# A change to a kernel

A Trainium2 kernel in raw Bass. Each change is traced through the code before it is run; then its result is given, and at the end why.

## The inputs

From the reference program:

~~~python
D_MODEL = 1024
BATCH = 1
SEQ = 1024
DEPTH = 1
DEC_BATCH = 8
DEC_SEQ = 8
PAST_LEN = 8192
PAGE_SIZE = 128
POOL_WINDOWS = (2, 4, 8, 16)
POOL_GROUPS = len(POOL_WINDOWS)
POOL_GROUP_DIM = D_MODEL // 8
POOL_WIDTH = POOL_GROUPS * POOL_GROUP_DIM
POOL_HIST = max(POOL_WINDOWS) - 1
ML_HEADS = 4
ML_WIDTH = D_MODEL
ML_HEAD_DIM = ML_WIDTH // ML_HEADS
ML_CHUNK = 64
M_INIT = -1e30
D_FF = ((8 * D_MODEL + 3 * 256 - 1) // (3 * 256)) * 256
EPS = 1e-6
IN_WIDTHS = (POOL_WIDTH, ML_WIDTH, ML_WIDTH, ML_WIDTH, ML_WIDTH, ML_HEADS, ML_HEADS, D_MODEL, D_MODEL)
N_IN = sum(IN_WIDTHS)
IN_SPLITS = tuple(sum(IN_WIDTHS[:i + 1]) for i in range(len(IN_WIDTHS) - 1))
kernel_name = "hybrid_pool_mlstm_adaln_decode_step"
_drawn_inputs = setup_inputs
def setup_inputs(seed: int = 0) -> dict:
    key = jax.random.key(seed)
    ks = jax.random.split(key, 32)
    nrm = lambda i, shape, s=1.0: jax.random.normal(ks[i], shape, jnp.float32) * s
    D, H, DK = D_MODEL, ML_HEADS, ML_HEAD_DIM
    return {
        "x_prompt": nrm(0, (BATCH, SEQ, D)),
        "x_sample": nrm(1, (DEC_BATCH, DEC_SEQ, D)),
        "c_prompt": nrm(2, (BATCH, D)),
        "c_sample": nrm(3, (DEC_BATCH, D)),
        "state_pool": nrm(4, (DEPTH, DEC_BATCH, POOL_HIST, POOL_WIDTH)),
        "state_mlstm_c": nrm(5, (DEPTH, DEC_BATCH, H, DK, DK), 0.5),
        "state_mlstm_n": nrm(6, (DEPTH, DEC_BATCH, H, DK), 0.5),
        "state_mlstm_m": nrm(7, (DEPTH, DEC_BATCH, H)),
        "g_mix": 1.0 + nrm(8, (DEPTH, D), 0.02),
        "g_ffn": 1.0 + nrm(9, (DEPTH, D), 0.02),
        "g_final": 1.0 + nrm(10, (D,), 0.02),
        "w_ada": nrm(11, (DEPTH, D, 6 * D), 0.5 * D ** -0.5),
        "b_ada": nrm(12, (DEPTH, 6 * D), 0.02),
        "w_in": nrm(13, (DEPTH, D, N_IN), D ** -0.5),
        "b_igate": nrm(14, (DEPTH, H), 0.1),
        "b_fgate": jnp.linspace(3.0, 6.0, H, dtype=jnp.float32)[None, :] + nrm(15, (DEPTH, H), 0.1),
        "w_pool": nrm(16, (DEPTH, POOL_GROUPS, POOL_GROUP_DIM, POOL_GROUP_DIM), POOL_GROUP_DIM ** -0.5),
        "s_pool": 0.5 + nrm(17, (DEPTH, POOL_WIDTH), 0.1),
        "g_head": 1.0 + nrm(18, (DEPTH, ML_WIDTH), 0.02),
        "w_branch_pool": nrm(19, (DEPTH, POOL_WIDTH, D), POOL_WIDTH ** -0.5),
        "w_branch_mlstm": nrm(20, (DEPTH, ML_WIDTH, D), ML_WIDTH ** -0.5),
        "w_out": nrm(21, (DEPTH, D, D), D ** -0.5),
        "w_gate_up": nrm(22, (DEPTH, D, 2 * D_FF), D ** -0.5),
        "w_down": nrm(23, (DEPTH, D_FF, D), D_FF ** -0.5),
    }
def setup_inputs(seed=0):
    import zlib
    import numpy as np
    out = dict(_drawn_inputs(seed))
    spreads = {}
    factors = {'g_ffn': 8.0, 'g_final': 8.604, 's_pool': 3.757, 'g_head': 27.84}
    for name, (base, spread) in spreads.items():
        noise = np.random.default_rng([zlib.crc32(name.encode()), seed]).standard_normal(out[name].shape)
        drawn = base * np.exp(spread * noise) if base else spread * noise
        out[name] = __import__('jax').numpy.asarray(drawn.astype(out[name].dtype))
    for name, factor in factors.items():
        out[name] = (out[name] * factor).astype(out[name].dtype)
    return out
~~~

## The kernel

This version passes the check below. Parts that the changes do not touch are left out, as marked.

~~~python
from contextlib import ExitStack
import concourse.bass as bass
from concourse import mybir
F32 = mybir.dt.float32
F32R = mybir.dt.float32r
ALU = mybir.AluOpType
ACT = mybir.ActivationFunctionType
ds = bass.ds
P = 128
D = 1024
KT = D // P
SEQ = 1024
NB, NT = 8, 8
SMP = NB * NT
T = SEQ + SMP
TT = 9
CH = ((0, 384), (384, 768), (768, T))
GRP = 1 + NB
PW = 512
PG = PW // P
HIST = 15
H = 4
HD = 256
CK = 128
NCK = SEQ // CK
HC = H * NCK
GL = CK + NT
# ... lines 28 to 33 stand in the diff
NA = 6 * KT
V_MIX, V_FFN, V_FIN, V_HEAD, V_POOL, V_ADA = 0, 8, 16, 24, 32, 36
NV = V_ADA + NA
SH1, SC1, GT1, SH2, SC2, GT2 = (KT * j for j in range(6))
Z_U, Z_Q, Z_K, Z_V, Z_O, Z_GP, Z_GM, Z_X, Z_D = 0, 4, 12, 20, 28, 36, 44, 52, 60
GATE_COL = PW + 4 * D
U_L1, U_L2, U_BP, U_BM, U_OUT, U_FFN = 1, 29, 53, 57, 65, 73
T_SS, T_GATE, T_L1, T_L2, T_YP, T_BP, T_BM, T_OUT, T_N2, T_FFN = 8, 9, 10, 38, 62, 66, 74, 82, 90, 91
# ... lines 42 to 74 left out
def trunk(nc, x_prompt, x_sample, c_prompt, c_sample, state_pool, state_c, state_n, state_m,
# ... lines 76 to 84 left out
    top = ExitStack()
    with top:
        top.enter_context(nc.allow_non_contiguous_dma(reason="single columns of gates, stabilisers and normalisers"))
        def sem(name):
            return top.enter_context(nc.semaphore(name))
        def sb(stack, name, shape, dt=F32):
            return stack.enter_context(nc.sbuf_tensor(name, shape, dt))
        ident = sb(top, "ident", [P, P])
        ones = sb(top, "ones", [P, P])
        vec = sb(top, "vec", [P, NV])
# ... lines 95 to 97 left out
        epsc = sb(top, "epsc", [P, 1])
# ... lines 99 to 101 left out
        act_hi = sb(top, "act_hi", [P, KT, T], F32R)
        act_lo = sb(top, "act_lo", [P, KT, T], F32R)
# ... lines 104 to 122 left out
        h32 = stage
# ... lines 124 to 132 left out
        gates = sb(gtab, "gates", [8, T])
        tab = {n: sb(gtab, "tab_" + n, [HC, GL]) for n in
               ("ig", "fg", "abs", "exp", "ln", "lf", "b", "r", "cm", "g", "negg", "mt", "winter", "emt", "wend", "wend16")}
        zeros = sb(gtab, "zeros", [HC, GL])
        ngend = sb(gtab, "ngend", [HC, 2])
        rows2 = sb(gtab, "rows2", [1, 2, HC])
        mnext = sb(gtab, "mnext", [1, HC])
        mprow = sb(gtab, "mprow", [1, HC])
# ... lines 141 to 146 stand in the diff
        neggb = sb(mls, "neggb", [P, 2, H, CK])
        mask = sb(mls, "mask", [P, CK])
        cur = sb(mls, "cur", [P, 2, 5, H])
        vext = sb(mls, "vext", [P, H, E1])
        wexp = sb(mls, "wexp", [P, 2, H, CK])
        pT = sb(mls, "pT", [P, H, CK])
        kw = sb(mls, "kw", [P, H, HD])
        hs = sb(mls, "hs", [P, H, E1])
        hn = sb(mls, "hn", [P, H, E1])
        hf = sb(mls, "hf", [P, H, HD])
        sm = sb(mls, "sm", [P, 8, H])
        mls.close()
        smp = ExitStack()
        kb = sb(smp, "kb", [SMP, NB, HD])
        hsS = sb(smp, "hsS", [SMP, E1])
        oin = sb(smp, "oin", [P, 2, T])
        qkvs = sb(smp, "qkvs", [P, 2, 6, SMP])
        qm = sb(smp, "qm", [P, NB, 2, SMP])
        argS = sb(smp, "argS", [SMP, 2, SMP])
        wexpS = sb(smp, "wexpS", [SMP, 2, SMP])
        pTS = sb(smp, "pTS", [SMP, SMP])
        ks = sb(smp, "ks", [SMP, HD])
        vs = sb(smp, "vs", [SMP, E1])
        hnS = sb(smp, "hnS", [SMP, E1])
        hfS = sb(smp, "hfS", [SMP, HD])
        curD = sb(smp, "curD", [P, 2, NB])
        curC = sb(smp, "curC", [SMP, 2, 4])
        wmask = sb(smp, "wmask", [SMP, 2, NB])
# ... lines 175 to 186 stand in the diff
        dT = sb(grp, "dT", [P, 2, T])
        yp32 = sb(grp, "yp32", [P, T])
        grp.close()
        cs.append(sb(smp, "cs1", [P, NB, 2, E1]))
        smp.close()
        YP0 = KT - PG
        sq = sb(top, "sq", [P, T])
        ssq = sb(top, "ssq", [P, T])
        ffn = ExitStack()
        a_hi = sb(ffn, "a_hi", [P, 2, T], F32R)
        a_lo = sb(ffn, "a_lo", [P, 2, T], F32R)
        a32 = sb(ffn, "a32", [P, 2, T])
        sil = sb(ffn, "sil", [P, T])
# ... lines 200 to 202 left out
        dense = top.enter_context(nc.psum_tensor("dense", [P, 6, 512], F32))
        misc = top.enter_context(nc.psum_tensor("misc", [P, 2, 512], F32))
        def pair(name):
            return [sem(name + "0"), sem(name + "1")]
        consts_ready = sem("consts_ready")
        c_in = sem("c_in")
        small_in, nrow_in, ulast_in, wpool_in = sem("small_in"), sem("nrow_in"), sem("ulast_in"), sem("wpool_in")
# ... lines 210 to 216 stand in the diff
        csig_ready, silu_ready = sem("csig_ready"), sem("silu_ready")
        xsq_ready, ssq_ready, xn_ready = sem("xsq_ready"), sem("ssq_ready"), sem("xn_ready")
        std_ready, diag_ready, x_spilled = sem("std_ready"), sem("diag_ready"), sem("x_spilled")
        h32_ready, hhi_ready, h_ready = sem("h32_ready"), sem("hhi_ready"), sem("h_ready")
        dve_step, act_step, pool_step = sem("dve_step"), sem("act_step"), sem("pool_step")
        gates_ready, gates_out, gates_in = sem("gates_ready"), sem("gates_out"), sem("gates_in")
        lnterm_ready, cummax_ready, mprow_ready = sem("lnterm_ready"), sem("cummax_ready"), sem("mprow_ready")
        g_ready, gexp_ready, tables_ready = sem("g_ready"), sem("gexp_ready"), sem("tables_ready")
        tables_out, tables_in = sem("tables_out"), sem("tables_in")
        ext_in, d_out = sem("ext_in"), sem("d_out")
        qk_in, v_in, mls_init, chunk_prep = pair("qk_in"), pair("v_in"), sem("mls_init"), sem("chunk_prep")
        weights_exp, inter_ready = sem("weights_exp"), sem("inter_ready")
        msq_ready, hstd_ready, hf_ready = sem("msq_ready"), sem("hstd_ready"), sem("hf_ready")
        outs = sem("outs")
        head_in, cs_out = pair("head_in"), pair("cs_out")
        vs_init, head_prep, head_keys, head_kb = sem("vs_init"), sem("head_prep"), sem("head_keys"), sem("head_kb")
        pe_passed, pool_passed = sem("pe_passed"), sem("pool_passed")
        n_ready, nO_ready = sem("n_ready"), sem("nO_ready")
        d_in = pair("d_in")
        yphi_ready = sem("yphi_ready")
        gin_in, oin_in = pair("gin_in"), pair("oin_in")
        yml32_ready, ymlhi_ready, yml_ready = sem("yml32_ready"), sem("ymlhi_ready"), sem("yml_ready")
        m32_ready, mhi_ready, m_ready = sem("m32_ready"), sem("mhi_ready"), sem("m_ready")
        xsum_ready, x1n_ready = sem("xsum_ready"), sem("x1n_ready")
        h2f_ready, h2hi_ready, h2_ready = sem("h2f_ready"), sem("h2hi_ready"), sem("h2_ready")
        sil_ready, a32_ready, ahi_ready = sem("sil_ready"), sem("a32_ready"), sem("ahi_ready")
        x2_ready, x2sq_ready, x2sum_ready = sem("x2_ready"), sem("x2sq_ready"), sem("x2sum_ready")
        rcol_ready, xg_ready = sem("rcol_ready"), sem("xg_ready")
        ytok_act, ytok_dve, y_out = sem("ytok_act"), sem("ytok_dve"), pair("y_out")
# ... lines 246 to 248 left out
        def wait_full(eng, sems, k, i=0, per=0, inc=1):
            slot, n = turn(k, i, per)
            eng.wait_ge(sems[slot], n * inc + inc)
        def wait_free(eng, sems, k, i=0, per=0):
            slot, n = turn(k, i, per)
            if per or n:
                eng.wait_ge(sems[slot], n)
# ... lines 256 to 267 left out
        def row(ap3, k):
            return ap3[:, ds(k, 1), :].rearrange("p o t -> p (o t)")
# ... lines 270 to 276 left out
        def _(sp):
            def w_cols(w, col, n=P):
                return w[:, ds(col, n)].rearrange("(k p) n -> p k n", p=P)
            def load(n, src, i=0, per=0, kt=KT):
                wait_free(sp, raw_free, n, i, per)
                sp.dma_start(raw[:, n % 2, :].rearrange("p (k n) -> p k n", k=kt), src).then_inc(raw_in[n % 2], 16)
# ... lines 283 to 301 left out
            for s in range(2):
                sp.wait_ge(tile_free[s], KT // 2)
            sp.dma_start(z[Z_X:Z_X + KT].rearrange("k p t -> p k t"), xT[:, :, :]).then_inc(x_spilled, 16)
            sp.wait_ge(gates_ready, 2)
            sp.dma_start(gate_rows_p, gates[:, 0:SEQ]).then_inc(gates_out, 16)
            sp.dma_start(gate_rows_s, gates[:, SEQ:T]).then_inc(gates_out, 16)
# ... lines 308 to 327 left out
            for h in range(H):
                sp.dma_start(m_s[0, :, h:h + 1], tab["mt"][h * NB:(h + 1) * NB, GL - 1:GL]).then_inc(outs, 16)
            sp.dma_start(m_p[0], mnext[:, :].rearrange("p (h c) -> p h c", c=NCK)[:, :, NCK - 1]).then_inc(outs, 16)
# ... lines 331 to 356 left out
            sp.wait_ge(outs, 5 * 16)
            sp.wait_ge(d_out, 2 * PG * 16)
# ... lines 359 to 362 left out
            for j in range(2):
                l2_load(j)
            for s in range(2):
                sp.wait_ge(stage_out[s], 14 * 16)
            for c in range(2):
# ... lines 368 to 373 stand in the diff
                    if j % 3 == 1:
                        wait_full(sp, round_full, R_L2 + RPC * (j // 3) + 17, i - 1, 2 * RPC)
                        qk_load(j // 3, i * 2 + j // 3)
                        v_load(j // 3, i * 2 + j // 3)
            def bp_src(n):
                return w_bp[0][:, 256 * (n - U_BP):256 * (n - U_BP) + 256].rearrange("(k p) n -> p k n", p=P)
            for n in (U_BP, U_BP + 1):
# ... lines 381 to 388 stand in the diff
            def head_load(s, h):
                for g, zr in enumerate((Z_Q, Z_K, Z_V)):
                    sp.dma_start(qkvs[:, s, 2 * g:2 * g + 2, :],
                                 z[2 * h + zr:2 * h + zr + 2, :, SEQ:T].rearrange("j p t -> p j t")
                                 ).then_inc(head_in[s], 16)
                for b in range(NB):
                    sp.dma_start(cs[s][:, b, :, 0:HD], state_c[0, b, h].rearrange("(a p) e -> p a e", p=P)
                                 ).then_inc(head_in[s], 16)
            def head_store(s, h, b):
                for a in range(2):
                    wait_full(sp, round_free, R_SMP + RPH * h + 4 + 2 * b + a)
                sp.dma_start(c_s[0, b, h].rearrange("(a p) e -> p a e", p=P), cs[s][:, b, :, 0:HD]
                             ).then_inc(cs_out[s], 16)
            def gp_in(j):
                sp.wait_ge(stage_out[j % 2], (26 + j // 2) * 16)
                sp.dma_start(stage[:, j % 2, :], z[Z_GP + j]).then_inc(gin_in[j % 2], 16)
            def share_out(j):
# ... lines 406 to 419 stand in the diff
            wait_full(sp, round_free, R_UT + 1)
            sp.dma_start(pool_p[0, 0], urows[0:HIST, :]).then_inc(outs, 16)
            for b in range(NB):
                sp.dma_start(pool_s[0, b, HIST - NT:HIST], urows[HIST + b * NT:HIST + (b + 1) * NT, :]).then_inc(outs, 16)
            sp.dma_start(pool_s[0, :, 0:HIST - NT], state_pool[0, :, NT:HIST]).then_inc(outs, 16)
            for j in range(2):
                sp.dma_start(oin[:, j, :], z[Z_O + j]).then_inc(oin_in[j], 16)
            for h in range(H):
                load(U_BP + 2 + h, *((bp_src(U_BP + 2 + h), 0, 0, PG) if h < 2 else (w_cols(w_bm[0], P * (h - 2)),)))
# ... lines 429 to 442 left out
            for j in range(2, KT):
                sp.wait_ge(yml32_ready, j - 1)
                sp.dma_start(oin[:, j % 2, :], z[Z_O + j]).then_inc(oin_in[j % 2], 16)
                if j == 3:
                    wait_full(sp, round_free, R_NOUT)
                    sp.dma_start(n_s[0].rearrange("b h d -> (b h) d"), nout[:, :]).then_inc(outs, 16)
            def rows_in(k, src, i=0, per=0):
                wait_free(sp, tile_free, k, i, per)
                sp.dma_start(stage[:, k % 2, :], src).then_inc(gin_in[k % 2], 16)
            for s in range(2):
                sp.wait_ge(stage_out[s], 30 * 16)
            for j in range(KT):
                rows_in(T_BM + j, z[Z_GM + j])
                if j < 2:
                    sp.wait_ge(yml32_ready, KT - 1 + j)
                else:
                    sp.wait_ge(m32_ready, j - 1)
                sp.dma_start(oin[:, j % 2, :], z[Z_GP + j]).then_inc(oin_in[j % 2], 16)
# ... lines 461 to 492 left out
        def _(pool):
# ... lines 494 to 499 left out
            pool.memset(epsc[:, :], EPS).then_inc(consts_ready, 1)
# ... lines 501 to 503 left out
            for k in range(KT):
# ... lines 505 to 507 left out
                else:
                    pool.wait_ge(ssq_ready, k)
                    pool.tensor_tensor(xssq[:, :], xssq[:, :], xsq[:, k % 2, :], ALU.add).then_inc(ssq_ready, 1)
            wait_full(pool, tile_free, T_SS)
# ... lines 512 to 523 left out
            for g in range(PG):
                pool.dma_start(ext_p[:, g, HIST:HIST + SEQ], z[Z_U + g, :, 0:SEQ]).then_inc(ext_in, 16)
                pool.dma_start(ext_s[:, g, :, HIST:HIST + NT], smp3(z[Z_U + g, :, SEQ:T])).then_inc(ext_in, 16)
            pool.wait_ge(ext_in, 2 * PG * 16)
            wait_full(pool, round_free, R_COLS + 1)
            for g in range(PG):
# ... lines 530 to 549 left out
                pool.dma_start(z[Z_D + g, :, 0:SEQ], ext_p[:, g, HIST:HIST + SEQ]).then_inc(d_out, 16)
                pool.dma_start(smp3(z[Z_D + g, :, SEQ:T]), ext_s[:, g, :, HIST:HIST + NT]).then_inc(d_out, 16)
            pool.wait_ge(d_out, 2 * PG * 16)
            pool.wait_ge(tables_in, 18 * 16)
            pool.wait_ge(outs, 5 * 16)
# ... lines 555 to 557 left out
            pool.memset(vext[:, :, HD:E1], 1.0).then_inc(mls_init, 1)
            pool.memset(cst[:, :, :, :], 0.0).then_inc(mls_init, 1)
            with pool.Fori(0, NCK // 2) as i:
                for c in range(2):
                    ci = i * 2 + c
# ... lines 563 to 565 left out
                    pool.tensor_tensor(neggb[:, c, :, :], neggb[:, c, :, :],
                                       mask[:, :].unsqueeze(1).to_broadcast([P, H, CK]), ALU.add).then_inc(chunk_prep, 1)
                    pool.tensor_copy(cur[:, c, 0:4, :], colp[:, :, :].rearrange("p q (h c) -> p q h c", h=H)
                                     [:, :, :, ds(ci, 1)].rearrange("p q h o -> p q (h o)")).then_inc(chunk_prep, 1)
                    pool.tensor_copy(cur[:, c, 4, :], dec[:, 0, :].rearrange("p (h c) -> p h c", h=H)
                                     [:, :, ds(ci, 1)].rearrange("p h o -> p (h o)")).then_inc(chunk_prep, 1)
            for r in (R_UT - 2, R_UT - 1):
                wait_full(pool, round_free, r)
            pool.memset(vs[:, HD:E1], 1.0).then_inc(vs_init, 1)
# ... lines 575 to 587 left out
            with pool.Fori(0, H // 2) as i:
                for s in range(2):
# ... lines 590 to 592 left out
                    pool.tensor_tensor(argS[:, s, :], row(negg_s, h), maskS[:, :], ALU.add).then_inc(head_prep, 1)
                    pool.tensor_copy(curD[:, s, :], dec[:, 1, ds(h * NB, NB)]).then_inc(head_prep, 1)
                    pool.tensor_copy(curC[:, s, :], scol[:, :, ds(h, 1)].rearrange("p q o -> p (q o)")
                                     ).then_inc(pool_step, 1)
                    pool.wait_ge(pool_step, h + (base + 1))
                    pool.sem_inc(pool_passed, 1)
                    pool.tensor_scalar(wmask[:, s, :], blk[:, :], curC[:, s, 3:4], None, ALU.mult
                                       ).then_inc(head_prep, 1)
                    for b in range(NB):
                        pool.tensor_copy(qm[:, b, :, NT * b:NT * b + NT], qkvs[:, s, 0:2, NT * b:NT * b + NT]
                                         ).then_inc(head_prep, 1)
                    pool.wait_ge(outs, 13 * 16)
                    pool.wait_ge(head_keys, h + 1)
                    pool.wait_ge(head_prep, h * 11 + 11)
                    pool.sem_inc(pool_passed, 1)
                    for b in range(NB):
                        pool.tensor_scalar(kb[:, b, :], ks[:, :], wmask[:, s, b:b + 1], None, ALU.mult
                                           ).then_inc(head_kb, 1)
            wait_full(pool, tile_free, T_N2)
            for k in range(2, KT):
                pool.wait_ge(h2f_ready, k - 1)
                pool.tensor_tensor((sil[:, :], a32[:, 0, :])[k % 2], hmT[:, k, :], ssq[:, :], ALU.mult
                                   ).then_inc(x1n_ready, 1)
            for k in range(KT):
                pool.wait_ge(x2sq_ready, k + 1)
                s = (sq, sil)[k % 2][:, :]
                if k == 0:
                    pool.tensor_copy(ssq[:, :], s).then_inc(x2sum_ready, 1)
                else:
                    pool.wait_ge(x2sum_ready, k)
                    pool.tensor_tensor(ssq[:, :], ssq[:, :], s, ALU.add).then_inc(x2sum_ready, 1)
        @block.scalar
        def _(act):
# ... lines 626 to 629 left out
            def split_hi(n, i=0, per=0):
                wait_full(act, raw_in, n, i, per, inc=16)
                act.activation(w_hi[:, n % 2, :], raw[:, n % 2, :], ACT.Copy).then_inc(hi_ready, 1)
# ... lines 633 to 641 left out
            def col_std(r):
                wait_full(act, round_full, r)
                act.activation(rcol[:, 0:8], bank(r, 8), ACT.Sqrt, scale=1.0 / D, bias=epsc[:, 0:1]).then_inc(std_ready, 1)
                act.activation(rcol[0:SMP, 8:9], bank(r, 9, SMP)[:, 8:9], ACT.Sqrt, scale=1.0 / D,
                               bias=epsc[0:SMP, 0:1]).then_inc(std_ready, 1)
# ... lines 647 to 657 left out
            def squares(k):
                wait_full(act, tile_full, k)
# ... lines 660 to 662 left out
            def h_high(k):
                act.wait_ge(h32_ready, k + 1)
                act.activation(act_hi[:, k, :], h32[:, k % 2, :], ACT.Copy).then_inc(hhi_ready, 1)
# ... lines 666 to 668 left out
            for a in range(ADA0 // 2):
# ... lines 670 to 686 left out
                if a == A_NORM - 1:
                    wait_full(act, tile_full, T_SS)
                    copy2(T_SS, xssq[:, :]).then_inc(tile_free[T_SS % 2], 1)
# ... lines 690 to 696 left out
            wait_full(act, tile_full, T_GATE)
# ... lines 698 to 704 left out
            act.sem_inc(tile_free[T_GATE % 2], 1)
            split_hi(2)
            def evac(k, part, i=0, per=0, func=ACT.Copy):
                if part == 0:
                    wait_full(act, tile_full, k, i, per)
                    slot, m = turn(k - T_L1, i, per)
                    if per or m:
                        act.wait_ge(stage_out[slot], m * 16)
                    act.activation(wide(stage[:, k % 2, :]), tile_wide(k), func)
                else:
                    act.activation(stage[:, k % 2, 768:T], tile(k, 2), func).then_inc(tile_free[k % 2], 1)
            def store(k, dst, i=0, per=0):
                wait_full(act, tile_free, k, i, per)
# ... lines 718 to 741 left out
            act.activation(tab["exp"][:, :], tab["abs"][:, :], ACT.Exp, scale=-1.0).then_inc(act_step, 1)
# ... lines 743 to 751 left out
            act.activation(tab["emt"][:, :], tab["mt"][:, :], ACT.Exp, scale=-1.0).then_inc(gexp_ready, 1)
# ... lines 753 to 762 left out
            def chunk_act(c, i, slot):
                ci = i * 2 + c
                rb = R_L2 + RPC * c
                if slot == 0:
                    act.wait_ge(chunk_prep, ci * 3 + 3)
# ... lines 768 to 770 left out
                if slot in (0, 1):
                    r = rb + 1 + slot
                    wait_full(act, round_full, r, i, 2 * RPC)
                    for a in range(2):
                        h = 2 * slot + a
                        ins = act.activation(kw[:, h, :], bank(r)[:, HD * a:HD * a + HD], ACT.Copy,
                                             scale=cur[:, c, 3, h:h + 1])
                    ins.then_inc(round_free[r % 2], 1)
                if 4 <= slot < 20 and slot % 4 == 0:
                    h = slot // 4 - 1
                    r = rb + 5 + 4 * h
# ... lines 782 to 787 stand in the diff
                                   ).then_inc(hstd_ready, 1)
                if slot == 23:
                    for a in range(2):
                        r = rb + 21 + a
                        wait_full(act, round_full, r, i, 2 * RPC)
                        act.activation(hmT[:, 4 * a:4 * a + 4, ds(ci * CK, CK)],
                                       bank(r).rearrange("p (j t) -> p j t", t=CK), ACT.Copy
                                       ).then_inc(round_free[r % 2], 1)
            with act.Fori(0, 4) as i:
# ... lines 797 to 803 left out
            for g in range(PG):
                k = T_YP + g
                sc = vec[:, V_POOL + g:V_POOL + g + 1]
                wait_full(act, tile_full, k)
                if g:
                    wait_full(act, tile_free, k - 1)
                copy2(k, yp32[:, :], scale=sc)
                copy2(k, act_hi[:, YP0 + g, :], scale=sc).then_inc(yphi_ready, 1)
            with act.Fori(0, H // 2) as i:
                for s in range(2):
                    h = i * 2 + s
                    rb = R_SMP + RPH * s
                    act.wait_ge(head_prep, h * 11 + 11)
                    act.activation(wexpS[:, s, :], argS[:, s, :], ACT.Exp, bias=curC[:, s, 0:1]).then_inc(weights_exp, 1)
                    act.wait_ge(outs, 13 * 16)
                    wait_full(act, round_full, rb + 2, i, 2 * RPH)
                    act.activation(hsS[:, :], bank(rb + 2, E1, SMP), ACT.Copy, scale=curC[:, s, 1:2]
                                   ).then_inc(round_free[(rb + 2) % 2], 1)
                    act.wait_ge(msq_ready, h + (NCK + 1))
                    act.activation(smS[:, 4:5], smS[:, 3:4], ACT.Sqrt, scale=1.0 / HD, bias=epsc[0:SMP, 0:1]
                                   ).then_inc(hstd_ready, 1)
                    wait_full(act, round_full, rb + 20, i, 2 * RPH)
                    act.activation(hmT[:, ds(h * 2, 2), SEQ:T], bank(rb + 20, 128).rearrange("p (j t) -> p j t", t=SMP),
                                   ACT.Copy).then_inc(round_free[(rb + 20) % 2], 1)
                    split_hi(U_BP + 2 + s, i, 2)
            with act.Fori(0, KT // 2) as i:
                for j in range(2):
# ... lines 831 to 843 stand in the diff
                    split_hi(U_OUT + 2 + j, i, 2)
            col_std(R_N2)
            act.wait_ge(x1n_ready, 2)
            copy2(T_N2, ssq[:, :]).then_inc(tile_free[T_N2 % 2], 1)
            for k in range(KT):
                act.wait_ge(h2f_ready, k + 1)
                act.activation(act_hi[:, k, :], h32[:, k % 2, :], ACT.Copy).then_inc(h2hi_ready, 1)
            def silu(k, f, i, per=12):
                wait_full(act, tile_full, k, i, per)
                act.wait_ge(a32_ready, i * 2 + (f + 1))
                copy2(k, sil[:, :], ACT.Silu).then_inc(sil_ready, 1)
            def ffn_act(i, last=False):
                n, k = U_FFN + 1, T_FFN + 1
                for f in range(2):
# ... lines 858 to 860 left out
                    wait_full(act, tile_full, k + 2 * f, i, 12)
# ... lines 862 to 866 left out
                wait_full(act, tile_full, k + 3, i, 12)
# ... lines 868 to 870 left out
                for j in (4, 5):
                    wait_full(act, tile_full, last_tile(n + j), i, 12)
# ... lines 873 to 878 left out
            for k in range(KT):
# ... lines 880 to 882 left out
                act.activation((sq, sil)[k % 2][:, :], hmT[:, k, :], ACT.Square).then_inc(x2sq_ready, 1)
# ... lines 884 to 888 left out
            for tt in range(TT):
                k, rows = T_Y + tt, P if tt < 8 else SMP
                wait_full(act, tile_full, k)
# ... lines 892 to 896 left out
        def _(dve):
# ... lines 898 to 909 left out
            def split_lo(n, i=0, per=0):
                dve.wait_ge(hi_ready, i * per + (n + 1))
                dve.tensor_tensor(w_lo[:, n % 2, :], raw[:, n % 2, :], w_hi[:, n % 2, :].bitcast(F32), ALU.subtract
                                  ).then_inc(raw_free[n % 2], 1)
# ... lines 914 to 921 left out
            def low_rows(k, src, hi_sem, out_sem):
                dve.wait_ge(hi_sem, k + 1)
                dve.tensor_tensor(act_lo[:, k, :], src, act_hi[:, k, :].bitcast(F32), ALU.subtract).then_inc(out_sem, 1)
# ... lines 925 to 937 left out
            def take_x(k):
                wait_full(dve, tile_full, k)
                dve.wait_ge(xsq_ready, k + 1)
                dve.tensor_copy(wide(xT[:, k, :]), tile_wide(k))
                dve.tensor_copy(xT[:, k, 768:T], tile(k, 2)).then_inc(tile_free[k % 2], 1)
# ... lines 943 to 948 left out
            dve.tensor_copy(vec[:, :], bank(R_VEC, NV)).then_inc(round_free[R_VEC % 2], 1)
# ... lines 950 to 1019 left out
            def chunk_dve(c, i, slot):
                ci = i * 2 + c
# ... lines 1022 to 1035 left out
                if 4 <= slot < 20:
                    h, q = slot // 4 - 1, slot % 4
                    r = rb + 5 + 4 * h + q
                    if q == 1:
                        wait_full(dve, round_free, r - 1, i, per)
                        wait_full(dve, round_full, r, i, per)
                        dve.tensor_tensor(hn[:, h, :], bank(r, E1), hs[:, h, :], ALU.add).then_inc(round_free[r % 2], 1)
# ... lines 1043 to 1051 left out
                if slot == 20:
# ... lines 1053 to 1058 left out
                    dve.wait_ge(hstd_ready, ci + 1)
# ... lines 1060 to 1075 left out
            dve.tensor_copy(nT[:, :, :].rearrange("p a r -> p (a r)"), bank(R_UT, 2 * HC)).then_inc(round_free[R_UT % 2], 1)
            wait_full(dve, round_full, R_UT + 1)
            dve.tensor_copy(urows[:, :], bank(R_UT + 1, PW, HIST + SMP)).then_inc(round_free[(R_UT + 1) % 2], 1)
            wait_full(dve, round_free, R_UT)
            for g in range(PG):
                k = T_YP + g
                dve.wait_ge(yphi_ready, g + 1)
                dve.tensor_tensor(act_lo[:, YP0 + g, :], yp32[:, :], act_hi[:, YP0 + g, :].bitcast(F32), ALU.subtract
                                  ).then_inc(tile_free[k % 2], 1)
            def gated(k, dst, i, per):
                sg = stage[:, k % 2, :]
                wait_full(dve, tile_full, k, i, per)
                dve.tensor_tensor(wide(dst), tile_wide(k), wide(sg), ALU.mult)
                dve.tensor_tensor(dst[:, 768:T], tile(k, 2), sg[:, 768:T], ALU.mult).then_inc(tile_free[k % 2], 1)
            with dve.Fori(0, H // 2) as i:
                enter(i, 14)
                for s in range(2):
# ... lines 1093 to 1096 left out
                    def share(o):
                        wait_full(dve, gin_in, 2 * s + o, i, 4, 16)
# ... lines 1099 to 1103 left out
                    dve.tensor_copy(cs[s][:, :, :, HD], by_head(nT)).then_inc(n_ready, 1)
# ... lines 1105 to 1110 left out
                    dve.tensor_copy(ks[:, :], bank(rb + 1, HD, SMP)).then_inc(head_keys, 1)
                    dve.tensor_copy(vs[:, 0:HD], bank(rb + 1, 512, SMP)[:, HD:512]).then_inc(round_free[(rb + 1) % 2], 1)
# ... lines 1113 to 1125 left out
                    for b in range(NB):
                        for a in range(2):
                            r = 4 + 2 * b + a
                            full(r)
                            dve.scalar_tensor_tensor(out=cs[s][:, b, a, :], in0=cs[s][:, b, a, :],
                                                     scalar=curD[:, s, b:b + 1], in1=bank(rb + r, E1),
                                                     op0=ALU.mult, op1=ALU.add).then_inc(round_free[(rb + r) % 2], 1)
                        if b == 4:
                            share(0)
                        if b == 1:
# ... lines 1136 to 1138 left out
                            dve.tensor_scalar(hfS[:, :], hnS[:, 0:HD], smS[:, 6:7], None, ALU.mult).then_inc(hf_ready, 1)
                    for r in (18, 19):
                        wait_full(dve, round_free, rb + r, i, per)
                    dve.tensor_copy(by_head(nO), cs[s][:, :, :, HD]).then_inc(nO_ready, 1)
                    share(1)
                    split_lo(U_BP + 2 + s, i, 2)
# ... lines 1145 to 1173 stand in the diff
                dve.wait_ge(cs_out[s], 2 * NB * 16)
            link(dve.memset(ssq[:, :], 0.0))
            with dve.Fori(0, 4) as i:
                enter(i, 6)
                for j in range(2):
                    k = T_OUT + j
                    kt = i * 2 + j
# ... lines 1181 to 1186 stand in the diff
                                             op0=ALU.mult, op1=ALU.add)
                    dve.scalar_tensor_tensor(out=x1[:, 768:SEQ], in0=tile(k, 2, 0, 256), scalar=gt[:, 0:1],
                                             in1=xin[:, 768:SEQ], op0=ALU.mult, op1=ALU.add)
                    dve.tensor_tensor(x1[:, SEQ:T], gsm[:, 0, :], xin[:, SEQ:T], ALU.add).then_inc(tile_free[k % 2], 1)
# ... lines 1191 to 1197 stand in the diff
                                          in1=vec[:, V_FFN:V_FFN + KT].unsqueeze(2).to_broadcast([P, KT, GRP]),
                                          op0=ALU.add, op1=ALU.mult))
            recip_cols(2)
            diagonals(sq)
            for k in range(KT):
                s = (sil, a32[:, 0, :])[k % 2]
                s = s[:, :]
                if k < 2:
                    if k == 0:
                        wait_full(dve, tile_full, T_N2)
# ... lines 1208 to 1215 stand in the diff
            def silu_taken(k, m):
                dve.wait_ge(sil_ready, m)
                dve.sem_inc(tile_free[k % 2], 1)
            def ffn_dve(i, last=False):
                n, k = U_FFN + 1, T_FFN + 1
                for f in range(2):
                    if f:
                        silu_taken(k + 1, i * 2 + 2)
                        split_lo(n + 3, i, 6)
                    t = k + 2 * f
                    wait_full(dve, tile_full, t, i, 12)
                    dve.tensor_tensor(wide(a32[:, f, :]), tile_wide(t), wide(sil[:, :]), ALU.mult)
                    dve.tensor_tensor(a32[:, f, 768:T], tile(t, 2), sil[:, 768:T], ALU.mult).then_inc(a32_ready, 1)
                    dve.wait_ge(ahi_ready, i * 2 + (f + 1))
                    dve.tensor_tensor(a_lo[:, f, :], a32[:, f, :], a_hi[:, f, :].bitcast(F32), ALU.subtract
                                      ).then_inc(tile_free[t % 2], 1)
# ... lines 1232 to 1237 left out
                for o in range(KT):
# ... lines 1239 to 1241 left out
                    wait_full(dve, tile_full, t, i, 12)
# ... lines 1243 to 1247 left out
                    dve.tensor_tensor(smp3(g), smp3(tile(t, 2, 256, 320)), per_batch(gt[:, 1:GRP]), ALU.mult
                                      ).then_inc(tile_free[t % 2], 1)
                    wait_full(dve, tile_free, t, i, 12)
                    dve.tensor_tensor(x1[:, SEQ:T], g, x1[:, SEQ:T], ALU.add).then_inc(x2_ready, 1)
# ... lines 1252 to 1259 left out
            for tt in range(TT):
                k, rows = T_Y + tt, P if tt < 8 else SMP
                wait_full(dve, tile_full, k)
# ... lines 1263 to 1267 left out
        def _(pe):
            def one_pass(k, n, off, xr, p, first, last, x_hi, x_lo):
# ... lines 1270 to 1273 left out
                if last and p == 2:
                    ins.then_inc(tile_full[k % 2], 1)
            def products(k, n, off, kk, last, x_hi, x_lo):
                for p in range(3):
                    one_pass(k, n, off, kk, p, kk == 0, last, x_hi, x_lo)
            def halves(n, i=0, per=0):
                wait_full(pe, raw_free, n, i, per)
            def free_tile(k, i=0, per=0):
                wait_free(pe, tile_free, k, i, per)
# ... lines 1283 to 1286 left out
            def unit(n, k, i=0, per=0, between=None, tper=None):
                halves(n, i, per)
                free_tile(k, i, per if tper is None else tper)
                for kk in range(KT):
                    products(k, n, P * kk, kk, kk == KT - 1, act_hi, act_lo)
# ... lines 1292 to 1304 stand in the diff
                free_tile(k)
                for j in range(TT):
                    rows = P if j < 8 else SMP
                    c = j // 3
                    ins = pe.transpose(tile(k, c, P * (j - 3 * c), P * (j - 3 * c) + rows),
                                       xtok[0:rows, j, P * k:P * k + P], ident[0:rows, 0:rows])
                ins.then_inc(tile_full[k % 2], 1)
            def sum_partitions(k, src):
                free_tile(k)
                for c, (t0, t1) in enumerate(CH):
                    ins = pe.matmul(tile(k, c), ones[:, :], src[:, t0:t1], start=True, stop=True)
                ins.then_inc(tile_full[k % 2], 1)
# ... lines 1317 to 1334 left out
            for a in range(ADA0 // 2):
                r0, r1 = ada_rounds(a)
                wait_full(pe, ada_in, a, inc=16)
# ... lines 1338 to 1443 left out
            with pe.Fori(0, NCK // 2) as i:
                for j in range(6):
                    def between(kk, j=j):
                        chunk_pe(j // 3, i, (j % 3) * 8 + kk)
# ... lines 1448 to 1469 left out
            with pe.Fori(0, H // 2) as i:
                for s in range(2):
# ... lines 1472 to 1476 left out
                    def branch(lo, hi):
# ... lines 1478 to 1480 left out
                        for m in range(lo, hi):
                            o, kk, p = m // (3 * PG), m // 3 % PG, m % 3
# ... lines 1483 to 1597 left out
~~~

## The check

Each version is built for the chip and then run in the instruction-level simulator with its race detector on. The run must end, and the outputs must be finite and agree with the reference within bounds. A version can fail by a data race, a semaphore race, a deadlock, NaN or inf, wrong values, a read of memory that it has not written, or a refusal by the build. The simulator fills memory that was never written with NaN and refuses most reads of bytes that still belong to an earlier tile. The race detector takes semaphore waits and drains, with what follows from them, as order. Queue order serves between TensorE's matmuls and transposes, except in the row-tile case below; on another engine it does not order a compute instruction's write after an earlier compute instruction's read, whatever the distance. It also counts as data races, when nothing orders them, two engines on one PSUM bank and 32-partition quadrant, reads included; two matmuls from different row tiles of one tiling mode into one bank and quadrant; and two Pool instructions in which different Q7 cores both read or both write the same 16 partitions, the cores being counted from each operand's start partition. A wait on an engine's compute instruction covers its earlier compute instructions. Most reads of SBUF or PSUM bytes last written under another tensor's name are refused, padding included.

## Change 1, to the kernel above

~~~diff
--- before.py
+++ after.py
@@ -28,6 +28,7 @@
 E1 = HD + 1
 FF = 2816
 FT = FF // P
+LEAD = 2
 FI = FT // 2
 EPS = 1e-6
 NEG = -1e30
@@ -141,6 +142,9 @@
         invcnt = sb(gtab, "invcnt", [P, PG, 16])
         gtab.close()
         hmT = sb(top, "hmT", [P, KT, T])
+        nrow = sb(top, "nrow", [HC, HD])
+        ulast = sb(top, "ulast", [P, PG, HIST + SMP])
+        warm = sb(top, "warm", [P, 1])
         mls = ExitStack()
         cst = sb(mls, "cst", [P, H, 2, E1])
         qkv = sb(mls, "qkv", [P, 2, 24, CK])
@@ -175,12 +179,10 @@
         smS = sb(smp, "smS", [SMP, 8])
         maskS = sb(smp, "maskS", [SMP, SMP])
         blk = sb(smp, "blk", [SMP, NB])
-        nrow = sb(smp, "nrow", [HC, HD])
         nT = sb(smp, "nT", [P, 2, HC])
         nO = sb(smp, "nO", [P, 2, HC])
         nout = nrow
         urows = sb(smp, "urows", [HIST + SMP, PW])
-        ulast = sb(smp, "ulast", [P, PG, HIST + SMP])
         cs = [sb(smp, "cs0", [P, NB, 2, E1])]
         grp = ExitStack()
         wpool = sb(grp, "wpool", [P, PG, P])
@@ -210,7 +212,7 @@
         x_in = [sem(f"x_in{j}") for j in range(3)]
         raw_in, raw_free = pair("raw_in"), pair("raw_free")
         ada_in, ada_free = pair("ada_in"), pair("ada_free")
-        hi_ready = sem("hi_ready")
+        hi_ready, table_loaded = sem("hi_ready"), sem("table_loaded")
         tile_full, tile_free = pair("tile_full"), pair("tile_free")
         round_full, round_free = pair("round_full"), pair("round_free")
         stage_out = pair("stage_out")
@@ -368,6 +370,8 @@
                 v_load(c, c)
             for j in range(2, 6):
                 l2_load(j)
+            sp.dma_start(nrow[:, :], state_n[0].rearrange("b h d -> (b h) d")).then_inc(nrow_in, 16)
+            sp.dma_start(ulast[:, :, :], z[Z_U:Z_Q, :, SEQ - HIST:T].rearrange("g p t -> p g t")).then_inc(ulast_in, 16)
             with sp.Fori(1, 4) as i:
                 for j in range(6):
                     l2_load(j, i, 6)
@@ -381,8 +385,6 @@
                 load(n, bp_src(n), kt=PG)
             for r in (R_UT - 2, R_UT - 1):
                 wait_full(sp, round_free, r)
-            sp.dma_start(nrow[:, :], state_n[0].rearrange("b h d -> (b h) d")).then_inc(nrow_in, 16)
-            sp.dma_start(ulast[:, :, :], z[Z_U:Z_Q, :, SEQ - HIST:T].rearrange("g p t -> p g t")).then_inc(ulast_in, 16)
             sp.dma_start(wpool[:, :, :], w_pool[0].rearrange("g c d -> c g d")).then_inc(wpool_in, 16)
             for g in range(2):
                 sp.dma_start(dT[:, g, :], z[Z_D + g]).then_inc(d_in[g], 16)
@@ -406,14 +408,14 @@
                 wait_full(sp, tile_free, T_BP + j)
                 sp.dma_start(z[Z_GP + j], stage[:, j % 2, :]).then_inc(stage_out[j % 2], 16)
             head_load(0, 0)
-            for j in range(2):
-                gp_in(j)
+            for g in range(2, PG):
+                wait_full(sp, tile_full, T_YP + g - 2)
+                sp.dma_start(dT[:, g % 2, :], z[Z_D + g]).then_inc(d_in[g % 2], 16)
             for h in range(H):
                 sp.dma_start(c_p[0, 0, h].rearrange("(a p) e -> p a e", p=P), cst[:, h, :, 0:HD]).then_inc(outs, 16)
                 sp.dma_start(n_p[0, 0, h].rearrange("(a p o) -> p a o", p=P, o=1), cst[:, h, :, HD:E1]).then_inc(outs, 16)
-            for g in range(2, PG):
-                wait_full(sp, tile_full, T_YP + g - 2)
-                sp.dma_start(dT[:, g % 2, :], z[Z_D + g]).then_inc(d_in[g % 2], 16)
+            for j in range(2):
+                gp_in(j)
             for g in range(2, PG):
                 wait_full(sp, tile_free, T_YP + g)
             head_load(1, 1)
@@ -782,6 +784,9 @@
                     wait_full(act, round_full, r, i, 2 * RPC)
                     act.activation(hs[:, h, :], bank(r, E1), ACT.Copy, scale=cur[:, c, 1, h:h + 1]
                                    ).then_inc(round_free[r % 2], 1)
+                if slot in (18, 22):
+                    act.activation(warm[:, :], epsc[:, :], ACT.Sqrt if slot == 18 else ACT.Exp).then_inc(table_loaded, 1)
+                    act.wait_ge(table_loaded, ci * 2 + (1 if slot == 18 else 2))
                 if slot == 20:
                     act.wait_ge(msq_ready, ci + 1)
                     act.activation(sm[:, 4, :], sm[:, 3, :], ACT.Sqrt, scale=1.0 / HD, bias=epsc[:, 0:1]
@@ -831,13 +836,18 @@
                     kt = i * 2 + j
                     act.wait_ge(yml32_ready, kt + 1)
                     act.activation(row(act_hi, kt), row(hmT, kt), ACT.Copy).then_inc(ymlhi_ready, 1)
-            with act.Fori(0, 4) as i:
+            with act.Fori(0, 3) as i:
                 for j in range(2):
                     wait_full(act, tile_full, T_BM + j, i, 2)
                     split_hi(U_BM + 2 + j, i, 2)
+            wait_full(act, tile_full, T_BM + 6)
+            split_hi(U_OUT)
+            wait_full(act, tile_full, T_BM + 7)
             for k in range(KT):
                 act.wait_ge(m32_ready, k + 1)
                 act.activation(act_hi[:, k, :], hmT[:, k, :], ACT.Copy).then_inc(mhi_ready, 1)
+                if k == 1:
+                    split_hi(U_OUT + 1)
             with act.Fori(0, 4) as i:
                 for j in range(2):
                     wait_full(act, tile_full, T_OUT + j, i, 2)
@@ -1145,29 +1155,42 @@
                 leave(H // 2, 14)
             wait_full(dve, round_full, R_NOUT)
             dve.tensor_copy(nout[:, :], bank(R_NOUT, HD, HC)).then_inc(round_free[R_NOUT % 2], 1)
-            with dve.Fori(0, KT // 2) as i:
+            for kt in range(KT):
+                y = hmT[:, kt, :]
+                wait_full(dve, oin_in, kt, inc=16)
+                dve.scalar_tensor_tensor(out=y, in0=y, scalar=vec[:, V_HEAD + kt:V_HEAD + kt + 1], in1=oin[:, kt % 2, :],
+                                         op0=ALU.mult, op1=ALU.mult).then_inc(yml32_ready, 1)
+                if kt:
+                    dve.wait_ge(yml32_ready, kt)
+                    low_rows(kt - 1, hmT[:, kt - 1, :], ymlhi_ready, yml_ready)
+            dve.wait_ge(yml32_ready, KT)
+            low_rows(KT - 1, hmT[:, KT - 1, :], ymlhi_ready, yml_ready)
+            def merged(i, j, between=None):
+                k = T_BM + j
+                kt = i * 2 + j
+                m = row(hmT, kt)
+                wait_full(dve, gin_in, KT + j, i, 2, 16)
+                if between is None:
+                    wait_full(dve, raw_free, U_BM + 1 + j, i, 2)
+                gated(k, sq[:, :], i, 2)
+                wait_full(dve, tile_free, k, i, 2)
+                if between is not None:
+                    between()
+                wait_full(dve, oin_in, KT + j, i, 2, 16)
+                dve.tensor_tensor(m, oin[:, j, :], sq[:, :], ALU.add).then_inc(m32_ready, 1)
+                if between is None:
+                    split_lo(U_BM + 2 + j, i, 2)
+            def first_blocks():
+                low_rows(0, hmT[:, 0, :], mhi_ready, m_ready)
+                low_rows(1, hmT[:, 1, :], mhi_ready, m_ready)
+                split_lo(U_OUT + 1)
+            with dve.Fori(0, 3) as i:
                 for j in range(2):
-                    kt = i * 2 + j
-                    y = row(hmT, kt)
-                    wait_full(dve, oin_in, j, i, 2, 16)
-                    dve.scalar_tensor_tensor(out=y, in0=y, scalar=vec[:, ds(kt + V_HEAD, 1)], in1=oin[:, j, :],
-                                             op0=ALU.mult, op1=ALU.mult).then_inc(yml32_ready, 1)
-                    dve.wait_ge(ymlhi_ready, kt + 1)
-                    dve.tensor_tensor(row(act_lo, kt), y, row(act_hi, kt).bitcast(F32), ALU.subtract
-                                      ).then_inc(yml_ready, 1)
-            with dve.Fori(0, 4) as i:
-                for j in range(2):
-                    k = T_BM + j
-                    kt = i * 2 + j
-                    m = row(hmT, kt)
-                    wait_full(dve, gin_in, KT + j, i, 2, 16)
-                    wait_full(dve, raw_free, U_BM + 1 + j, i, 2)
-                    gated(k, sq[:, :], i, 2)
-                    wait_full(dve, tile_free, k, i, 2)
-                    wait_full(dve, oin_in, KT + j, i, 2, 16)
-                    dve.tensor_tensor(m, oin[:, j, :], sq[:, :], ALU.add).then_inc(m32_ready, 1)
-                    split_lo(U_BM + 2 + j, i, 2)
-            for k in range(KT):
+                    merged(i, j)
+            merged(3, 0)
+            dve.wait_ge(raw_free[U_OUT % 2], U_OUT // 2 + 1)
+            merged(3, 1, first_blocks)
+            for k in range(2, KT):
                 low_rows(k, hmT[:, k, :], mhi_ready, m_ready)
             dve.wait_ge(outs, 24 * 16)
             for s in range(2):
@@ -1181,6 +1204,7 @@
                     x1, xin = row(hmT, kt), stage[:, k % 2, :]
                     gt = mod[:, ds(kt + GT1, 1), :].rearrange("p o g -> p (o g)")
                     wait_full(dve, tile_full, k, i, 2)
+                    split_lo(U_OUT + 2 + j, i, 2)
                     wait_full(dve, gin_in, 16 + j, i, 2, 16)
                     link(dve.tensor_tensor(smp3(gsm[:, 0, :]), smp3(tile(k, 2, 256, 320)), per_batch(gt[:, 1:GRP]), ALU.mult))
                     dve.scalar_tensor_tensor(out=wide(x1), in0=tile_wide(k), scalar=gt[:, 0:1], in1=wide(xin),
@@ -1191,7 +1215,6 @@
                     wait_full(dve, tile_free, k, i, 2)
                     link(dve.tensor_tensor(sq[:, :], x1, x1, ALU.mult))
                     link(dve.tensor_tensor(ssq[:, :], ssq[:, :], sq[:, :], ALU.add))
-                    split_lo(U_OUT + 2 + j, i, 2)
                 leave(4, 6)
             dve.sem_inc(xsum_ready, 1)
             link(dve.scalar_tensor_tensor(out=amp2[:, :, :], in0=mod[:, SC2:SC2 + KT, :], scalar=1.0,
@@ -1208,8 +1231,10 @@
                     dve.tensor_tensor(wide(s), wide(hmT[:, k, :]), tile_wide(T_N2), ALU.mult)
                     dve.tensor_tensor(s[:, 768:T], hmT[:, k, 768:T], tile(T_N2, 2), ALU.mult).then_inc(x1n_ready, 1)
                 dve.wait_ge(x1n_ready, k + 1)
+                if k == 1:
+                    low_rows(0, h32[:, 0, :], h2hi_ready, h2_ready)
                 norm_rows(k, s, amp2, SH2, h2f_ready, h2_ready)
-                if k:
+                if k > 1:
                     low_rows(k - 1, h32[:, (k - 1) % 2, :], h2hi_ready, h2_ready)
             low_rows(KT - 1, h32[:, (KT - 1) % 2, :], h2hi_ready, h2_ready)
             dve.wait_ge(h2_ready, KT)
@@ -1292,13 +1317,16 @@
                     if between is not None:
                         between(kk)
             def two_units(n, k, ready):
-                for j in range(2):
-                    halves(n + j)
-                    free_tile(k + j)
-                for kk in range(KT):
-                    pe.wait_ge(ready, kk + 1)
-                    for j in range(2):
-                        products(k + j, n + j, P * kk, kk, kk == KT - 1, act_hi, act_lo)
+                for kk in range(KT + LEAD):
+                    for j, b in enumerate((kk, kk - LEAD)):
+                        if not 0 <= b < KT:
+                            continue
+                        if b == 0:
+                            halves(n + j)
+                            free_tile(k + j)
+                        if j == 0:
+                            pe.wait_ge(ready, kk + 1)
+                        products(k + j, n + j, P * b, b, b == KT - 1, act_hi, act_lo)
             def turn_x(k):
                 if k % 4 == 0:
                     pe.wait_ge(x_in[k // 4], 16)
~~~

### Trace

1. Hunks in order.
 - `LEAD = 2`: used only by `two_units`.
 - `nrow`, `ulast`, `warm` become `top` tensors after `hmT`; the first two leave `smp`.
 - New semaphore `table_loaded`.
 - SP: the `nrow`/`ulast` loads move ahead of `sp.Fori(1, 4)`; `dT` blocks 2 and 3 now precede the `c_p`/`n_p` stores and `gp_in`.
 - ACT: dummy Sqrt/Exp at slots 18 and 22; the last BM trip is peeled, with `split_hi(U_OUT + 1)` after block 1.
 - DVE: the yml loop is unrolled and skewed; `merged`/`first_blocks` are added; `split_lo` moves up in the OUT loop; `low_rows(0)` moves before `norm_rows(1)`.
 - PE: `two_units` is skewed by two blocks.

2. Space. `nrow` is 1024 bytes and `ulast` is 4·79·4 = 1264. In the `smp` phase the move is neutral except for `warm` (4 bytes before padding). `mls` holds about 64.4 KB against about 68.7 KB for the old `smp` with `cs1`, so its 2.3 KB growth stays below that peak. The `ffn` phase is smaller in its printed part. The total cannot be formed, and growth at the peak is a few bytes.

3. Does the early load of `nrow`/`ulast` hit live bytes? They lie after `hmT`, over what `gtab` or earlier stacks may have held. SP has passed `sp.wait_ge(outs, 5 * 16)` (the `mt` and `mnext` stores) and `sp.wait_ge(d_out, 2 * PG * 16)`, which covers the pool phase's stores. `qkv` was loaded close above by the same queue at this time. The `ulast` source `z[Z_U:Z_Q]` was written by L1 stores; `stage_out[s] >= 14 * 16` on both slots covers 28 tiles. Lines 359 to 362 are not visible.

4. New overlaps from the shift within `smp`. From the `mls` base, `cs0` starts near 33.5 KB and `grp` near 50.0 KB, so `wpool` now covers the end of `kw` (47.8 to 51.9 KB). PE reads `kw` in the state updates. The `wpool` load follows SP's waits on `R_UT - 2` and `R_UT - 1`, which ACT releases after PE's last transposes, and a wait on PE covers its earlier matmuls. `cs0` over `neggb`, `mask` and `cur` is loaded later still. `sq` and `ssq` take 8704 bytes and `oin` begins at 9248, so `gated(k, sq...)` misses it. `sil`, at 34.8 KB of that base, now lies wholly over `cs0`; its first printed write follows `dve.wait_ge(cs_out[s], 2 * NB * 16)`.

5. `warm`. Pool wrote `epsc` with `consts_ready`. ACT's first write comes after `chunk_prep`. Chunk ci adds two increments: ci=0 waits 1 and 2, ci=3 waits 7 and 8, ci=7 waits 15 and 16. Each write is awaited before the next. Lines 797 to 803 choose the slots; a full run of 24 fits these numbers.

6. SP reorder: can `dT` wait for something now behind it? `g=2` waits `tile_full` of T_YP, which needs `dT[0]` and `wpool`, both issued earlier. `g=3` waits T_YP+1, likewise. The stores and `gp_in` then need nothing held back, and `head_load(1, 1)` still follows the `tile_free` waits for T_YP+2 and +3, which protect `grp` under `cs1`.

7. Does `outs >= 13 * 16` still mean the `cst` stores? Five plus eight gives 13. Later stores to `outs` follow without an explicit wait for these eight, before and after the change. What is lost is that the `dT` loads used to sit behind `c_p` in the queue. The Trainium skill's DMA page says one queue does not order completion, so that was never an order. This leaves some residual doubt, as queue timing shifts.

8. Yml loop. For kt=0 the wait is `oin_in[0] >= 16`; for kt=1, `oin_in[1] >= 16`; for kt=7, `oin_in[1] >= 64`. These match the old expression. SP refills for j when `yml32_ready >= j - 1`, which means block j-2 has been read; DVE at kt=2 needs SP at `>= 1`, already met. `low_rows(kt-1)` waits `ymlhi_ready >= kt`, and ACT gives that after `yml32_ready >= kt`. Eight increments of `yml_ready` result.

9. BM tail. Trips i=0..2 split units 59..64. `merged(3, 0)` handles kt=6 and splits 65, whose `split_hi` follows T_BM+6, the tile of unit 63 in the same weight slot. Then `raw_free[1] >= 33` is the 33rd odd unit, 65, and covers the earlier `sq` read before `gated` rewrites it. For kt=7, DVE frees tile T_BM+7 and enters `first_blocks`: ACT needs T_BM+7 full (already seen by DVE) and `m32_ready >= 1, 2` (it stands at 7), so `mhi_ready` reaches 2. `split_hi(66)` follows with `hi_ready` 67, and `split_lo(66)` waits exactly 67. Slot 0 of `w_hi`/`w_lo` was last used by unit 64, complete with T_BM+7. No cycle: `m32_ready` 8 is not needed by ACT until k=7. The `oin` load for kt=7 needs only `m32_ready >= 6`. Is `act_lo` still being read by PE? `gated` waited on that last tile. Then k=2..7 complete `m_ready` at 8.

10. OUT loop. At i=0, j=0 `split_lo(67)` follows T_OUT full, which is unit 65 in the same slot; at i=3, j=1 it is unit 74 after unit 72. `link` counts remain 3 per j, 6 per trip. Could SP hold back load 67 until a tile that DVE now frees later? Only if it waited for T_OUT's release first; lines 461 to 492 are not shown. A load that follows its own `rows_in` by position waits only for tiles two back.

11. Norm 2. At k=1 DVE increments `x1n_ready` to 2 before `low_rows(0)` waits for `h2hi_ready >= 1`. ACT's `x1n_ready >= 2` gate is therefore open, and `h2f_ready` is 1. Placed one line higher this would hang; here it closes. At k=2 `low_rows(1)` runs, at k=7 `low_rows(6)`, then 7: every block once. `norm_rows(2)` finds block 0 already released.

12. `two_units`. kk=0,1: first tile only, b=0,1. kk=2: first tile b=2, then `halves(n+1)`, `free_tile(k+1)`, second tile b=0. kk=7: first tile b=7 with `tile_full`, second b=5. kk=9: second b=7, last. Each tile starts at b=0 and the two use different banks, so a reader of the first tile does not share a bank with the second. Block b=kk-2 was covered by the earlier `ready` wait. `halves(66)` at kk=2 needs DVE's `split_lo(66)`, which depends on no PE output beyond T_BM+7.

13. Weighing. No count, slot or aliasing fails in the printed lines. The riskiest new access is the early DMA into `nrow`/`ulast` over old `xtok`, `xT` and `gates` bytes, closed by SP's earlier waits. Next is DVE's wait on ACT inside `first_blocks`, closed by `tile_full` of T_BM+7 already having been seen. What remains is a possible hang through unseen SP order in the OUT loop, or a race on `outs`. The forecast is a pass.

Verdict before the run: it passes the check (chance of passing: 82 in 100).

### Result

The version failed with a semaphore race.

~~~text
SemaphoreRace: SP (I-418) increments semaphore 167:outs from 208 to 224 and is not ordered after Pool (I-1140)'s wait for it >= 208, which can be met by SP (I-392) (incremented it to 96), SP (I-393) (incremented it to 112), SP (I-394) (incremented it to 128), SP (I-395) (incremented it to 144), SP (I-396) (incremented it to 160), SP (I-397) (incremented it to 176), SP (I-398) (incremented it to 192), SP (I-399) (incremented it to 208) and also by SP (I-393) (incremented it to 112), SP (I-394) (incremented it to 128), SP (I-395) (incremented it to 144), SP (I-396) (incremented it to 160), SP (I-397) (incremented it to 176), SP (I-398) (incremented it to 192), SP (I-399) (incremented it to 208) and this update: on hardware the wait may pass after either.
~~~

## Trying a fix

The message concerns the count of `outs`. `m_s` and `m_p` bring it to 80, the eight `c_p`/`n_p` stores (I-392 to I-399) to 208, the `pool_p` store (I-418) to 224. Pool's `pool.wait_ge(outs, 13 * 16)` needs all eight. But 80 + 7·16 + 16 is 208 too: `pool_p` can stand in for I-392. SP never waits for the eight; `round_free` of `R_UT + 1` says nothing of them. Moving the `dT` loads ahead of the stores set this off: `tile_free` of T_YP+2 and T_YP+3 then follows loads that, likely, had ordered those increments. Step 7 saw the loss and dismissed it. A repair must order 224 after the eight. An SP wait does so for Pool's and ACT's waits and keeps the new load order.

~~~diff
--- before.py
+++ after.py
@@ -421,4 +421,5 @@
             head_load(1, 1)
             wait_full(sp, round_free, R_UT + 1)
+            sp.wait_ge(outs, 13 * 16)
             sp.dma_start(pool_p[0, 0], urows[0:HIST, :]).then_inc(outs, 16)
             for b in range(NB):
~~~

SP reaches `pool_p` only after `outs` is 208, so every later increment follows the eight that Pool and ACT count. The wait cannot hang: its stores are already issued by SP and need nothing behind them. No count or space changes, and the later wait for `24 * 16` still holds. The remaining risk is a second fault hidden by this one, in the shifted buffers or the moved `split_lo`, where some lines are left out. Chance of passing: 85 in 100.

The patched version passed the check.

The run confirms the order that the added `sp.wait_ge(outs, 13 * 16)` supplies; the patched version was not run on a chip. It cures the fault and keeps every hunk of the change. "A repair must order 224 after the eight" was too strict: ordering `pool_p` after both Pool's and ACT's waits, or giving the eight stores their own semaphore, would also serve. It gives up one overlap: SP now holds `pool_p` and all it issues afterwards until the eight stores have landed. The hunks that moved loads and splits were not tested alone.

## Why change 1 failed

A wait for a count is safe from an uncounted increment that could stand in for a counted one only if that follows the wait or the counted increments. By the Trainium skill's DMA page, a semaphore increment lands after every earlier write of its engine, and a 128-partition `dT` load uses all 16 engines; awaiting its product covered the stores and their increments. PE's wait for `d_in` stands in lines left out; it is inferred from the first version's pass, since without it PE's read of `dT` would race with the load. On a chip, `kb` and `hsS` could overwrite `cst` bytes still being stored.

The trace in hindsight. Step 7 had the place and let it go. "Never an order" was too strong: one queue does not order completion in general, but an increment follows its engine's earlier writes, so SP's later waits, which rested on the `dT` loads behind the stores, did cover them. The count 5 + 8 = 13 was right, but it was never asked which other increments could make 208.

Step 6 tested the SP reorder for deadlock and for `grp` under `cs1`, but not for what covered the stores. Following SP's `tile_free` waits for T_YP+2 and T_YP+3 back to the `dT` loads would have shown that those loads now precede the stores. Step 13 then ranked "a race on `outs`" as a leftover and forecast a pass. Its "No count, slot or aliasing fails in the printed lines" was false: the count of `outs` did.

Step 11 is wrong that `low_rows(0)` would hang one line higher. That place is before `dve.wait_ge(x1n_ready, k + 1)` but still after the instruction that raises `x1n_ready` to 2, so ACT's gate would open there too.

Steps 6 and 9 hold: in the patched version neither the SP reorder nor DVE's wait on ACT in `first_blocks` hangs.

To carry over. When DMAs are reordered around stores whose semaphore later stores also raise, list every increment that could meet each wait for a count. Order each uncounted increment after the counted ones or after the wait itself, or give the counted stores a separate semaphore.
